# Loading the round count later on the Scalar and Tensor engines, moving the last squares to the Vector engine, and adding filler matmuls in the last expert team

A Trainium2 kernel in raw Bass, reviewed for correctness before it was run.

## The reference

~~~python
import math
import jax, jax.numpy as jnp
from jax import lax
import numpy as np
D_MODEL = 1024
BATCH = 1
SEQ = 512
DEPTH = 1
D_LRU = 1024
LRU_HEADS = 16
LRU_HEAD_DIM = D_LRU // LRU_HEADS
CONV_WIDTH = 4
LRU_C = 8.0
D_POOL = 512
POOL_WINDOWS = (2, 4, 8, 16)
POOL_GROUPS = len(POOL_WINDOWS)
POOL_GROUP_DIM = D_POOL // POOL_GROUPS
D_IN = 2 * D_LRU + D_POOL + 2 * D_MODEL
N_GROUPS = 4
EXPERTS_PER_GROUP = 8
N_EXPERTS = N_GROUPS * EXPERTS_PER_GROUP
TOP_K_EXPERT = 2
D_EXPERT = 512
EXPERT_BLOCK = 256
PLE_DIM = 256
EPS = 1e-6
kernel_name = "hybrid_rglru_pool_hmoe_ple"
def rms_norm(x, g):
    xf = x.astype(jnp.float32)
    y = xf * lax.rsqrt(jnp.mean(xf * xf, axis=-1, keepdims=True) + EPS)
    return (y * g.astype(jnp.float32)).astype(x.dtype)
def causal_depthwise_conv(x, w, b):
    c = x.shape[-1]
    y = lax.conv_general_dilated(x, w[:, None, :].astype(x.dtype), window_strides=(1,),
                                 padding=[(CONV_WIDTH - 1, 0)],
                                 dimension_numbers=('NWC', 'WIO', 'NWC'),
                                 feature_group_count=c)
    return y + b.astype(x.dtype)
def _lin_rec_combine(c1, c2):
    a1, b1 = c1
    a2, b2 = c2
    return a1 * a2, a2 * b1 + b2
def rg_lru(x, w_r, b_r, w_i, b_i, lam):
    bsz, s, _ = x.shape
    xf = x.astype(jnp.float32)
    xh = xf.reshape(bsz, s, LRU_HEADS, LRU_HEAD_DIM)
    r = jax.nn.sigmoid(jnp.einsum('bshi,hij->bshj', xh, w_r.astype(jnp.float32)).reshape(bsz, s, D_LRU) + b_r.astype(jnp.float32))
    i = jax.nn.sigmoid(jnp.einsum('bshi,hij->bshj', xh, w_i.astype(jnp.float32)).reshape(bsz, s, D_LRU) + b_i.astype(jnp.float32))
    log_a = -LRU_C * r * jax.nn.softplus(-lam.astype(jnp.float32))
    a = jnp.exp(log_a)
    mult = jnp.sqrt(-jnp.expm1(2.0 * log_a))
    u = mult * (i * xf)
    _, h = lax.associative_scan(_lin_rec_combine, (a, u), axis=1)
    return h.astype(x.dtype)
def multiscale_pool(x, w_pool, scale):
    bsz, s, _ = x.shape
    xg = x.astype(jnp.float32).reshape(bsz, s, POOL_GROUPS, POOL_GROUP_DIM)
    csum = jnp.cumsum(xg, axis=1)
    pos = jnp.arange(s, dtype=jnp.float32)
    outs = []
    for g, w in enumerate(POOL_WINDOWS):
        c = csum[:, :, g]
        shifted = jnp.pad(c, ((0, 0), (w, 0), (0, 0)))[:, :s]
        count = jnp.minimum(pos + 1.0, float(w))[None, :, None]
        outs.append((c - shifted) / count - xg[:, :, g])
    pooled = jnp.stack(outs, axis=2)
    mixed = jnp.einsum('bsgc,gcd->bsgd', pooled, w_pool.astype(jnp.float32)).reshape(bsz, s, D_POOL)
    return (mixed * scale.astype(jnp.float32)).astype(x.dtype)
def hierarchical_moe(u, w_rg, b_rg, w_re, b_re, w_gate_e, w_up_e, w_down_e):
    n, d = u.shape
    uf = u.astype(jnp.float32)
    group_logits = uf @ w_rg.astype(jnp.float32) + b_rg.astype(jnp.float32)
    g_idx = jnp.argmax(group_logits, axis=-1)
    p_group = jnp.take_along_axis(jax.nn.softmax(group_logits, axis=-1), g_idx[:, None], axis=-1)
    exp_logits = (uf @ w_re.astype(jnp.float32) + b_re.astype(jnp.float32)).reshape(n, N_GROUPS, EXPERTS_PER_GROUP)
    sel = jnp.take_along_axis(exp_logits, g_idx[:, None, None], axis=1)[:, 0]
    top_v, top_i = lax.top_k(sel, TOP_K_EXPERT)
    gates = p_group * jax.nn.softmax(top_v, axis=-1)
    expert_ids = g_idx[:, None].astype(jnp.int32) * EXPERTS_PER_GROUP + top_i.astype(jnp.int32)
    a_tot = n * TOP_K_EXPERT
    flat_e = expert_ids.reshape(-1)
    flat_tok = jnp.repeat(jnp.arange(n, dtype=jnp.int32), TOP_K_EXPERT)
    flat_w = gates.reshape(-1)
    order = jnp.argsort(flat_e)
    e_s = flat_e[order]
    tok_s = flat_tok[order]
    w_s = flat_w[order]
    counts = jnp.bincount(flat_e, length=N_EXPERTS)
    padded = ((counts + EXPERT_BLOCK - 1) // EXPERT_BLOCK) * EXPERT_BLOCK
    pad_end = jnp.cumsum(padded)
    pad_start = pad_end - padded
    start = jnp.cumsum(counts) - counts
    dest = pad_start[e_s] + (jnp.arange(a_tot, dtype=jnp.int32) - start[e_s])
    num_blocks = (a_tot + N_EXPERTS * (EXPERT_BLOCK - 1) + EXPERT_BLOCK - 1) // EXPERT_BLOCK
    rows = num_blocks * EXPERT_BLOCK
    row_tok = jnp.full((rows,), n, dtype=jnp.int32).at[dest].set(tok_s)
    u_pad = jnp.concatenate([u, jnp.zeros((1, d), u.dtype)], axis=0)
    xb = u_pad[row_tok].reshape(num_blocks, EXPERT_BLOCK, d)
    block_expert = jnp.minimum(
        jnp.searchsorted(pad_end, jnp.arange(num_blocks, dtype=jnp.int32) * EXPERT_BLOCK, side='right'),
        N_EXPERTS - 1)
    def expert_block(args):
        xblk, e = args
        h = jax.nn.silu(xblk @ w_gate_e[e]) * (xblk @ w_up_e[e])
        return h @ w_down_e[e]
    y = lax.map(expert_block, (xb, block_expert)).reshape(rows, d)
    contrib = y[dest] * w_s[:, None].astype(y.dtype)
    return jax.ops.segment_sum(contrib, tok_s, num_segments=n)
def setup_inputs(seed: int = 0) -> dict:
    key = jax.random.key(seed)
    ks = jax.random.split(key, 32)
    L, D = DEPTH, D_MODEL
    nrm = lambda k, shape, scale: jax.random.normal(k, shape, jnp.float32) * scale
    a_lo, a_hi = 0.9 ** (1.0 / LRU_C), 0.999 ** (1.0 / LRU_C)
    a0 = jax.random.uniform(ks[9], (L, D_LRU), jnp.float32, a_lo, a_hi)
    return {
        "x": nrm(ks[0], (BATCH, SEQ, D), 1.0),
        "p": nrm(ks[1], (DEPTH, BATCH, SEQ, PLE_DIM), 1.0),
        "norm_mix_g": 1.0 + nrm(ks[2], (L, D), 0.05),
        "w_in": nrm(ks[3], (L, D, D_IN), D ** -0.5),
        "conv_w": nrm(ks[4], (L, CONV_WIDTH, D_LRU), CONV_WIDTH ** -0.5),
        "conv_b": nrm(ks[5], (L, D_LRU), 0.02),
        "w_rg": nrm(ks[6], (L, LRU_HEADS, LRU_HEAD_DIM, LRU_HEAD_DIM), LRU_HEAD_DIM ** -0.5),
        "b_rg": nrm(ks[7], (L, D_LRU), 0.02),
        "w_ig": nrm(ks[8], (L, LRU_HEADS, LRU_HEAD_DIM, LRU_HEAD_DIM), LRU_HEAD_DIM ** -0.5),
        "b_ig": nrm(ks[10], (L, D_LRU), 0.02),
        "lru_lambda": jnp.log(a0) - jnp.log1p(-a0),
        "w_pool": nrm(ks[11], (L, POOL_GROUPS, POOL_GROUP_DIM, POOL_GROUP_DIM), POOL_GROUP_DIM ** -0.5),
        "pool_scale": 1.0 + nrm(ks[12], (L, D_POOL), 0.05),
        "w_up_a": nrm(ks[13], (L, D_LRU, D), D_LRU ** -0.5),
        "w_up_b": nrm(ks[14], (L, D_POOL, D), D_POOL ** -0.5),
        "w_out": nrm(ks[15], (L, D, D), D ** -0.5),
        "norm_ffn_g": 1.0 + nrm(ks[16], (L, D), 0.05),
        "w_router_group": nrm(ks[17], (L, D, N_GROUPS), D ** -0.5),
        "b_router_group": nrm(ks[18], (L, N_GROUPS), 0.01),
        "w_router_expert": nrm(ks[19], (L, D, N_EXPERTS), D ** -0.5),
        "b_router_expert": nrm(ks[20], (L, N_EXPERTS), 0.01),
        "w_gate_e": nrm(ks[21], (L, N_EXPERTS, D, D_EXPERT), D ** -0.5),
        "w_up_e": nrm(ks[22], (L, N_EXPERTS, D, D_EXPERT), D ** -0.5),
        "w_down_e": nrm(ks[23], (L, N_EXPERTS, D_EXPERT, D), D_EXPERT ** -0.5),
        "norm_ple_g": 1.0 + nrm(ks[24], (L, D), 0.05),
        "w_ple": nrm(ks[25], (L, PLE_DIM, D), PLE_DIM ** -0.5),
        "w_ple_gate": nrm(ks[26], (L, D, D), D ** -0.5),
        "final_norm_g": 1.0 + nrm(ks[27], (D,), 0.05),
    }
def reference(x, p, norm_mix_g, w_in, conv_w, conv_b, w_rg, b_rg, w_ig, b_ig, lru_lambda,
              w_pool, pool_scale, w_up_a, w_up_b, w_out, norm_ffn_g,
              w_router_group, b_router_group, w_router_expert, b_router_expert,
              w_gate_e, w_up_e, w_down_e, norm_ple_g, w_ple, w_ple_gate, final_norm_g):
    bsz, s, d = x.shape
    h = x
    for l in range(DEPTH):
        u = rms_norm(h, norm_mix_g[l])
        z = u @ w_in[l]
        xa = z[..., :D_LRU]
        ya = z[..., D_LRU:2 * D_LRU]
        xb = z[..., 2 * D_LRU:2 * D_LRU + D_POOL]
        gate_logits = z[..., 2 * D_LRU + D_POOL:]
        xa = causal_depthwise_conv(xa, conv_w[l], conv_b[l])
        ha = rg_lru(xa, w_rg[l], b_rg[l], w_ig[l], b_ig[l], lru_lambda[l]) * jax.nn.gelu(ya)
        hb = multiscale_pool(xb, w_pool[l], pool_scale[l])
        gates = jax.nn.sigmoid(gate_logits.astype(jnp.float32)).astype(h.dtype)
        merged = gates[..., :d] * (ha @ w_up_a[l]) + gates[..., d:] * (hb @ w_up_b[l])
        h = h + merged @ w_out[l]
        u = rms_norm(h, norm_ffn_g[l])
        moe_out = hierarchical_moe(u.reshape(bsz * s, d), w_router_group[l], b_router_group[l],
                                   w_router_expert[l], b_router_expert[l],
                                   w_gate_e[l], w_up_e[l], w_down_e[l])
        h = h + moe_out.reshape(bsz, s, d)
        u = rms_norm(h, norm_ple_g[l])
        ple_gate = jax.nn.sigmoid((u @ w_ple_gate[l]).astype(jnp.float32)).astype(h.dtype)
        h = h + ple_gate * (p[l] @ w_ple[l])
    return rms_norm(h, final_norm_g)
_drawn_inputs = setup_inputs
def setup_inputs(seed=0):
    import zlib
    import numpy as np
    out = dict(_drawn_inputs(seed))
    spreads = {}
    factors = {'b_rg': 23.68,
     'b_ig': 17.827,
     'b_router_group': 3.137,
     'b_router_expert': 3.835,
     'norm_ple_g': 6.846}
    for name, (base, spread) in spreads.items():
        noise = np.random.default_rng([zlib.crc32(name.encode()), seed]).standard_normal(out[name].shape)
        drawn = base * np.exp(spread * noise) if base else spread * noise
        out[name] = __import__('jax').numpy.asarray(drawn.astype(out[name].dtype))
    for name, factor in factors.items():
        out[name] = (out[name] * factor).astype(out[name].dtype)
    return out
~~~

## The kernel before

This version passed the check below.

Parts that the change does not touch are left out, as marked.

~~~python
from contextlib import ExitStack
import concourse.bass as bass
from concourse import mybir
ALU = mybir.AluOpType
ACT = mybir.ActivationFunctionType
AX = mybir.AxisListType
F32 = mybir.dt.float32
F32R = mybir.dt.float32r
BF16 = mybir.dt.bfloat16
I32 = mybir.dt.int32
U32 = mybir.dt.uint32
P = 128
EPS = 1e-6
LRU_C = 8.0
WINDOWS = (2, 4, 8, 16)
GELU_CUBIC = 0.044715
GELU_SCALE = 1.5957691216057308
SLOTS = 8
SLOT = 4096
LEAD = 9
C = 64
BIG = 1e30
def build(nc, x, p, norm_mix_g, w_in, conv_w, conv_b, w_rg, b_rg, w_ig, b_ig, lru_lambda, w_pool, pool_scale,
          w_up_a, w_up_b, w_out, norm_ffn_g, w_router_group, b_router_group, w_router_expert, b_router_expert,
          w_gate_e, w_up_e, w_down_e, norm_ple_g, w_ple, w_ple_gate, final_norm_g, out):
    _, S, D = x.shape
    TT = S // P
    KD = D // P
    NX = conv_w.shape[2] // P
    NB = w_up_b.shape[1] // P
    NG = b_router_group.shape[1]
    NE = b_router_expert.shape[1]
    PG = NE // NG
    FE = w_gate_e.shape[3]
    KF = FE // P
    KP = p.shape[3] // P
    NL = NG + NE
    HALF = D // 2
    FAR = 4096
    PAIRS = NE // 2
    TEAM = 4
    TEAMS = NE // TEAM
# ... lines 43 to 51 left out
    FIRST_MERGE = 6
    FIRST_UP = 8
    LAG = 2
    FIRST_OUT = len(blocks) - 2
# ... lines 56 to 64 left out
    y_rows = nc.dram_tensor("expert_rows", [2 * S, D], F32, kind="Internal").ap()
    ctx = ExitStack()
    with ctx:
        def sb(name, shape, dt=F32):
            return ctx.enter_context(nc.sbuf_tensor(name, shape, dt))
        def sem(name):
            return ctx.enter_context(nc.semaphore(name))
# ... lines 72 to 76 left out
        PAD = WINDOWS[-1]
        W = PAD + S
# ... lines 79 to 148 left out
        NV = 8 * NX + NB
# ... lines 150 to 189 left out
        bank = [ctx.enter_context(nc.psum_tensor(f"bank{b}", [P, 512], F32)) for b in range(8)]
# ... lines 191 to 318 left out
        PIECES = {LEAD: 3, LEAD + 1: 3, LEAD + 2: 2, LEAD + 3: 2}
        LEFT_LAST = range(5, LEAD)
# ... lines 321 to 371 left out
        LAST = len(gate_parts) - 1
# ... lines 373 to 377 left out
        def _(sp):
            for i in range(TT):
                sp.dma_start(xin[:, i, :], x[0, i * P:(i + 1) * P, :]).then_inc(x_in[i], 16)
            def dense(w, k0, cols):
                return w[0].rearrange("(k p) n -> p k n", p=P)[:, k0:k0 + 4, cols:cols + 512]
            def load_expert(n):
# ... lines 384 to 388 left out
                sp.dma_start(expert_slots[n % LEAD], src).then_inc(slot_full[n % LEAD], 16)
            def load_part(n, first, last, landed_):
                which, e = loads[n]
                src = (w_gate_e, w_up_e, w_down_e)[which][0, e].rearrange("(p k) n -> p (k n)", p=P)
# ... lines 393 to 413 left out
            for n, h in halves:
# ... lines 415 to 422 left out
                if (n, h) == (FIRST_OUT, 1):
                    for i in range(TT):
                        sp.dma_start(h1[:, i, :], x[0, i * P:(i + 1) * P, :]).then_inc(x_back[i], 16)
                    load_expert(0)
            for n in range(1, LEFT_LAST.start):
                sp.wait_ge(tile_done, 4 * (FIRST_OUT if n < 3 else FIRST_OUT + 1))
                load_expert(n)
            sp.wait_ge(first_half_used, 1)
# ... lines 431 to 433 left out
            for n in LEFT_LAST:
                load_part(n, 2, 4, slot_full[n])
            sp.wait_ge(rounds_ready, 1)
            wg = w_ple_gate[0].rearrange("(p k) n -> p k n", p=P)
            def load_gate(step):
# ... lines 439 to 442 left out
            with sp.Fori(0, rounds) as r:
# ... lines 444 to 487 left out
                with sp.Else():
# ... lines 489 to 492 left out
                    load_gate(0)
            sp.wait_ge(row_free, rounds * PAIRS + 2)
            for i in range(TT):
                for k in range(2):
# ... lines 497 to 500 left out
            load_gate(3)
            sp.wait_ge(h1_restored, rounds * TT)
            sp.dma_start(final_gain, final_norm_g.partition_broadcast(P)).then_inc(final_gain_in, 16)
            for q in range(2 * TT - 1):
# ... lines 505 to 510 left out
        def _(pool):
# ... lines 512 to 518 left out
            nc.gpsimd.memset(ident[:, :], 0.0).then_inc(pool_step, 1)
            nc.gpsimd.memset(before[:, :], 1.0).then_inc(pool_step, 1)
            steps = 2
            pool.wait_ge(pool_step, 2)
# ... lines 523 to 525 left out
            nc.gpsimd.affine_select(out=before[:, :], in_=before[:, :], compare_op=ALU.is_gt, fill=0.0, base=0,
                                    pattern=[[1, P]], channel_multiplier=-1).then_inc(const_ready, 1)
            nc.gpsimd.memset(ones[:, :], 1.0).then_inc(const_ready, 1)
            nc.gpsimd.iota(iota[:, :], pattern=[[1, C]], base=0, channel_multiplier=0,
                           allow_small_or_imprecise_dtypes=True).then_inc(const_ready, 1)
            nc.gpsimd.iota(token[:, :], pattern=[[P, TT]], base=-FAR, channel_multiplier=1,
                           allow_small_or_imprecise_dtypes=True).then_inc(const_ready, 1)
            nc.gpsimd.memset(row_base[:, :], float(FAR)).then_inc(const_ready, 1)
            pool.wait_ge(const_ready, 7)
# ... lines 535 to 565 left out
            low(5)
            pool.wait_ge(rounds_ready, 1)
            rounds = pool.value_load(rounds_i[0:1, 0:1], min_val=1, max_val=S // C)
            pool.sem_inc(row_free, 2)
# ... lines 570 to 586 left out
        def _(act):
# ... lines 588 to 669 left out
            def merge_gate(kind, j):
                t = position[kind, j]
                act.wait_ge(tile_done, t + 1)
                if kind == "gb":
                    nc.scalar.activation(gate_b(j), bank[t % 4][:, :], ACT.Sigmoid).then_inc(gate_b_ready, 1)
                else:
                    if j >= 4:
                        act.wait_ge(merged_sum, j - 3)
                    else:
                        act.wait_ge(norm_done, TT)
                    nc.scalar.activation(gate_a(j), bank[t % 4][:, :], ACT.Sigmoid).then_inc(gate_a_ready, 1)
# ... lines 681 to 711 left out
            def row_norm(i):
                after(nc.scalar.activation(junk[:, :], h1[:, i, :], ACT.Square, accum_out=ssq[:, TT + i:TT + i + 1]))
                nc.scalar.activation(std[:, TT + i:TT + i + 1], ssq[:, TT + i:TT + i + 1], ACT.Sqrt, bias=eps[:, 0:1],
                                     scale=1.0 / D).then_inc(row_std_done, 1)
            def copy_row_half(i, h):
# ... lines 717 to 739 left out
            row_norm(TT - 1)
            copy_scores(TT - 1)
            row_high(TT - 1)
            act.wait_ge(gdiff_ready, 1)
            nc.scalar.activation(g4[:, 3, :, :], g4[:, 0, :, :], ACT.Exp).then_inc(gexp_ready, 1)
            act.wait_ge(ediff_ready, 1)
            nc.scalar.activation(t4[:, 7, :], t4[:, 6, :], ACT.Exp).then_inc(eexp_ready, 1)
            def copy_xT(at, k):
                act.wait_ge(xT_psum, at + (k // 2 + 1))
                nc.scalar.activation(xT(k), bank[4 + k // 2][:, k % 2 * TEAM * C:(k % 2 + 1) * TEAM * C], ACT.Copy,
                                     scale=gain_col[:, k:k + 1]).then_inc(xT_ready, 1)
            def sigmoid(n0, m):
                act.wait_ge(factor_ready, n0 + (m + 1))
                act.wait_ge(gate_psum, n0 + (m + 1))
                if m >= 1:
                    act.wait_ge(hT_psum, n0 + m)
                nc.scalar.activation(sig[:, :], bank[2][:, :], ACT.Sigmoid, scale=factor[:, m, 1:2]).then_inc(sig_ready, 1)
            def scale_y(n0, m):
                act.wait_ge(y_psum, n0 + (m + 1))
                act.wait_ge(row_free, n0 + (m + 1))
                nc.scalar.activation(yrow(m)[:, HALF:D], y_bank(m, 1)[:, :], ACT.Copy, scale=factor[:, m, 0:1]).then_inc(y_stored, 1)
            act.wait_ge(rounds_ready, 1)
            rounds = act.value_load(rounds_i[0:1, 0:1], min_val=1, max_val=S // C)
            with act.Fori(0, rounds) as r:
                n0 = act.snap(r * PAIRS)
                for k in range(KD):
                    copy_xT(n0 * 2, k)
                for team in range(TEAMS):
                    sigmoid(n0, 2 * team)
                    if team >= 1:
                        scale_y(n0, 2 * team - 1)
                    sigmoid(n0, 2 * team + 1)
                    if team == 0:
                        scale_y(n0, 0)
                    if team < TEAMS - 1:
                        act.wait_ge(gate_up_psum, n0 + (2 * team + 2))
                        for k in range(KD):
                            copy_xT(n0 * 2 + KD // 2 * (team + 1), k)
                    if team >= 1:
                        scale_y(n0, 2 * team)
                scale_y(n0, PAIRS - 1)
            def gate_high(step):
                h, ks = gate_steps[step]
                act.wait_ge(pg_in[step], 16)
                for k in range(ks.start, ks.stop):
                    ins = nc.scalar.activation(gate_part("high", h)[:, k, :], gate_part("whole", h)[:, k, :], ACT.Copy,
                                               scale=ple_gain_col[:, k:k + 1])
                ins.then_inc(pg_high_ready, 1)
            def copy_ple(q):
# ... lines 789 to 794 left out
            def norm_h2(i):
                act.wait_ge(h2_ready, i + 1)
                norm(2 * TT + i, h1[:, i, :])
            def copy_h2T(i):
                copy_transposed(2 * (TT + i), h2T_high, (4, 5, 6, 7))
                copy_transposed(2 * (TT + i) + 1, h2T_high, (4, 5, 6, 7))
            def gate_sigmoid(q):
                i, _, width = gate_parts[q]
                act.wait_ge(pg_psum, q + 1)
                if q == 0:
                    act.wait_ge(h2_rstd_ready, 1)
                if q >= 2:
                    act.wait_ge(h3_ready, q - 1)
                nc.scalar.activation(psig[:, q % 2, 0:width], gate_bank(q)[:, 0:width], ACT.Sigmoid,
                                     scale=rstd[:, 2 * TT + i:2 * TT + i + 1]).then_inc(pg_sig, 1)
            def first_square(i):
                act.wait_ge(h3_ready, i + 1)
                n = 3 * TT + i
                nc.scalar.activation(y_back(i, 1)[:, 0:HALF], h1[:, i, 0:HALF], ACT.Square,
                                     accum_out=ssq[:, n:n + 1]).then_inc(half_square, 1)
            after(nc.scalar.activation(std[:, 2 * TT:2 * TT + 1], eps[:, :], ACT.Sqrt))
            for q in range(4):
# ... lines 817 to 821 left out
                copy_ple(q)
            copy_h2T(1)
            norm_h2(0)
            norm_h2(1)
            copy_h2T(2)
            act.wait_ge(h2_ready, TT)
            gate_high(2)
            norm_h2(2)
            copy_h2T(3)
            norm_h2(3)
            gate_sigmoid(0)
            gate_high(3)
            for q in range(1, TT):
                gate_sigmoid(q)
                first_square(q - 1)
            first_square(TT - 1)
            def square(q, into):
                i, col0, width = gate_parts[q]
                act.wait_ge(h3_ready, q + 1)
                return nc.scalar.activation(junk[:, col0:col0 + width], h1[:, i, col0:col0 + width], ACT.Square,
                                            accum_out=ssq[:, into:into + 1])
            for q in range(TT, LAST + 1):
                i, n = gate_parts[q][0], 3 * TT + gate_parts[q][0]
                gate_sigmoid(q)
                if q == LAST - 1:
                    square(q, TT).then_inc(half_square, 1)
                    continue
                after(nc.scalar.activation(std[:, n:n + 1], eps[:, :], ACT.Sqrt))
                if q == LAST:
                    act.wait_ge(half_square, TT + 1)
                after(square(q, i))
                act.wait_ge(half_bias, 1 if q < LAST else 2)
                nc.scalar.activation(std[:, n:n + 1], ssq[:, i:i + 1], ACT.Sqrt, bias=rstd[:, i:i + 1],
                                     scale=1.0 / D).then_inc(std_done, 1)
            act.wait_ge(weighted_ready, 1)
            act.wait_ge(last_rstd_ready, 1)
            after(nc.scalar.activation(result(TT - 1)[:, 0:HALF], weighted, ACT.Copy, scale=rstd[:, 4 * TT - 1:4 * TT]))
            act.dma_start(out[0, (TT - 1) * P:TT * P, 0:HALF], result(TT - 1)[:, 0:HALF]).then_inc(stored, 16)
        @block.vector
        def _(dve):
            v = nc.vector
            steps = 0
            def after(ins):
                nonlocal steps
                steps += 1
                ins.then_inc(dve_chain, 1)
                dve.wait_ge(dve_chain, steps)
            def normalise(n, q, src, dst):
                dve.wait_ge(std_done, n + 1)
                after(v.reciprocal(rstd[:, q:q + 1], std[:, q:q + 1]))
                v.scalar_tensor_tensor(out=dst, in0=src, scalar=rstd[:, q:q + 1], in1=gain[:, :], op0=ALU.mult,
                                       op1=ALU.mult).then_inc(norm_done, 1)
            def uT_split(q, high=uT_high, low=uT_low):
# ... lines 875 to 913 left out
            def conv(c):
# ... lines 915 to 917 left out
                for d in (1, 2, 3):
                    ins = v.scalar_tensor_tensor(out=y[:, d:S], in0=z[:, 0:S - d], scalar=tap(3 - d, c), in1=y[:, d:S],
                                                 op0=ALU.mult, op1=ALU.add)
                    if d < 3:
                        after(ins)
                    else:
                        ins.then_inc(conv_done, 1)
            def xc_split(c):
# ... lines 926 to 1081 left out
            after(v.tensor_reduce(t4[:, 0, 0:1], bank[2][:, 4 * NE:5 * NE], AX.X, ALU.max))
            v.tensor_scalar(rounds_i[:, :], t4[:, 0, 0:1], 1.0 / C, 0.5 - 0.5 / C, ALU.mult, ALU.add).then_inc(rounds_ready, 1)
            dve.wait_ge(gexp_ready, 1)
            after(v.tensor_reduce(t4[:, 8, :], g4[:, 3, :, :], AX.X, ALU.add))
# ... lines 1086 to 1118 left out
            def restore(n0, i):
                dve.wait_ge(gate_up_psum, n0 + PAIRS)
                v.tensor_tensor(h1_whole[:, i, :].rearrange("p (q k) -> p k q", k=KD), rows_high(i), rows_low(i),
                                ALU.add).then_inc(h1_restored, 1)
            dve.wait_ge(rounds_ready, 1)
            rounds = dve.value_load(rounds_i[0:1, 0:1], min_val=1, max_val=S // C)
            with dve.Fori(0, rounds) as r:
                n0 = dve.snap(r * PAIRS)
                for team in range(TEAMS):
# ... lines 1128 to 1132 left out
                    if team < TEAMS - 1:
                        make_pick(team + 1)
                    else:
                        make_pick(0, slice(0, 2))
                        make_pick(0, slice(2, TT))
# ... lines 1138 to 1150 left out
            v.tensor_copy(pT[:, 1, :], bank[7][:, :]).then_inc(pT1_ready, 1)
            dve.wait_ge(row_free, rounds * PAIRS + 1)
            dve.wait_ge(h1_restored, rounds * TT)
            def add_choice(i, k):
                dve.wait_ge(y_in[k][i], 16)
                ins = v.tensor_tensor(h1[:, i, :], (h1_whole, h1)[k][:, i, :], y_back(i, k), ALU.add)
                if k == 0:
                    after(ins)
                else:
                    ins.then_inc(h2_ready, 1)
            def add_y(i):
# ... lines 1162 to 1173 left out
            add_y(3)
            split_h2(2)
            gate_low(dve, 2)
            split_h2(3)
            dve.wait_ge(std_done, 2 * TT)
            v.reciprocal(rstd[:, 2 * TT:3 * TT], std[:, 2 * TT:3 * TT]).then_inc(h2_rstd_ready, 1)
            gate_low(dve, 3)
            dve.wait_ge(ple_ready, 2 * TT)
            dve.wait_ge(final_gain_in, 16)
            for q, (i, col0, width) in enumerate(gate_parts):
                cols = slice(col0, col0 + width)
                n = 3 * TT + i
                dve.wait_ge(pg_sig, q + 1)
                after(v.tensor_tensor(psig[:, q % 2, 0:width], psig[:, q % 2, 0:width], ple[:, i, cols], ALU.mult))
                v.tensor_tensor(h1[:, i, cols], h1[:, i, cols], psig[:, q % 2, 0:width], ALU.add).then_inc(h3_ready, 1)
                if q == TT - 1:
                    dve.wait_ge(half_square, TT)
                    v.tensor_scalar(rstd[:, 0:TT], ssq[:, 3 * TT:4 * TT], 1.0 / D, EPS, ALU.mult,
                                    ALU.add).then_inc(half_bias, 1)
                    dve.wait_ge(h3_ready, TT)
                    v.tensor_tensor(weighted, h1[:, i, 0:HALF], final_gain[:, 0:HALF], ALU.mult).then_inc(weighted_ready, 1)
                if q == LAST - 1:
                    dve.wait_ge(half_square, TT + 1)
                    dve.wait_ge(half_bias, 1)
                    v.scalar_tensor_tensor(out=rstd[:, i:i + 1], in0=ssq[:, TT:TT + 1], scalar=1.0 / D, in1=rstd[:, i:i + 1],
                                           op0=ALU.mult, op1=ALU.add).then_inc(half_bias, 1)
                elif q >= TT:
                    dve.wait_ge(h3_ready, q + 1)
                    dve.wait_ge(std_done, 2 * TT + i + 1)
                    ins = v.reciprocal(rstd[:, n:n + 1], std[:, n:n + 1])
                    if q == LAST:
                        ins.then_inc(last_rstd_ready, 1)
                        dve.wait_ge(last_rstd_ready, 1)
                    else:
                        after(ins)
                    for g in range(2):
                        if (q, g) == (LAST, 0):
                            continue
                        part = slice(g * HALF, (g + 1) * HALF)
                        v.scalar_tensor_tensor(out=result(i)[:, part], in0=h1[:, i, part], scalar=rstd[:, n:n + 1],
                                               in1=final_gain[:, part], op0=ALU.mult, op1=ALU.mult).then_inc(final_ready, 1)
        @block.tensor
        def _(pe):
            def mm(*a, **k):
                return nc.tensor.matmul(*a, **k)
            pe.wait_ge(const_ready, 2)
            def transpose_rows(q, src, banks):
                i, h = q // 2, q % 2
                if h == 0:
                    pe.wait_ge(norm_done, i + 1)
                if q % (2 * TT) >= 4:
                    pe.wait_ge(ut_low, q - 3)
                for k in range(4):
                    ins = nc.tensor.transpose(bank[banks[q % 4]][:, k * P:(k + 1) * P],
                                              src[:, i % TT, (4 * h + k) * P:(4 * h + k + 1) * P], ident[:, :])
                ins.then_inc(ut_psum, 1)
            def warm_up(products):
                for _ in range(products):
                    nc.tensor.transpose(bank[2][:, 0:P], ident[:, :], ident[:, :])
            def keep_busy(products):
                for _ in range(products):
                    mm(bank[3][:, 0:P], ones[:, :], before[:, :], start=True, stop=True)
            for q in range(2 * TT):
                if q == 2 * TT - 2:
                    warm_up(7)
                transpose_rows(q, xin, (4, 5, 6, 7))
            pe.wait_ge(small_in, 16 * 6)
            nc.tensor.transpose(bank[3][:, 0:NV], vecs[0:NV, :], ident[0:NV, 0:NV]).then_inc(vec_psum, 1)
            warm_up(11)
            pe.wait_ge(ut_low, 2 * TT)
            def lru_gates(c):
                pe.wait_ge(xc_low_ready, c + 1)
                if c >= 2:
                    pe.wait_ge(i_ready, c - 1)
                if c == 0:
                    pe.wait_ge(diag_low_ready, 1)
                for w in range(2):
                    dst = bank[4 + 2 * (c % 2) + w][:, :]
                    mm(dst, diag_high[:, c, w, :], xc_high(c), start=True, stop=False)
                    mm(dst, diag_low[:, c, w, :], xc_high(c), start=False, stop=False)
                    ins = mm(dst, diag_high[:, c, w, :], xc_low(c), start=False, stop=True)
                ins.then_inc(gates_psum, 1)
            def mix(g):
                pe.wait_ge(pooled, g + 1)
                if g % 2 == 0:
                    pe.wait_ge(i_ready, NX - 1 + g // 2)
                mm(bank[4 + g][:, :], wpool[:, g, :], xbp[:, g, PAD:W], start=True, stop=True).then_inc(mixed, 1)
            def by_k(tile):
                return lambda k: tile[:, k, :]
# ... lines 1263 to 1266 left out
            def transpose_h1(i):
                pe.wait_ge(h1_ready, TT + i + 1)
                for h in range(2):
# ... lines 1270 to 1272 left out
                    for k in range(4):
                        ins = nc.tensor.transpose(bank[4 + q % 3][:, k * P:(k + 1) * P],
                                                  h1[:, i, :].rearrange("p (q k) -> p k q", k=KD)[:, 4 * h + k, :], ident[:, :])
                    ins.then_inc(rows_psum, 1)
            def scores(i):
# ... lines 1278 to 1281 left out
                for k in range(KD):
                    if (i, k) == (TT - 1, KD // 2):
                        pe.wait_ge(last_rows_ready, 1)
                    ins = mm(bank[0][k % 2 * 64:k % 2 * 64 + NL, i * P:(i + 1) * P], wrt[:, k, :], h1T(i)[:, k, :],
                             start=(k < 2), stop=(k >= KD - 2))
                ins.then_inc(scores_psum, 1)
            def logits(i):
                if i == 0:
                    pe.wait_ge(fold_ready, 1)
                pe.wait_ge(scores_ready, i + 1)
                mm(bank[7 if i < 2 else 1][:, i * 64:i * 64 + NL], scoresT(i), fold[0:64 + NL, :],
                   start=True, stop=True).then_inc(logits_psum, 1)
            def places(half):
                pe.wait_ge(routed_ready, 2 * half + 1)
                for i in range(2 * half, 2 * half + 2):
                    dst = bank[2][:, i * NE:(i + 1) * NE]
                    ins = mm(dst, before[:, :], routed_bf[:, i, :], start=True, stop=(i == 0))
                    for j in range(i):
                        ins = mm(dst, ones[:, :], routed_bf[:, j, :], start=False, stop=(j == i - 1))
                if half == 1:
                    for i in range(TT):
                        ins = mm(bank[2][:, 4 * NE:5 * NE], ones[:, :], routed_bf[:, i, :], start=(i == 0), stop=(i == TT - 1))
                ins.then_inc(places_psum, 1)
            for t, (kind, c) in enumerate(tiles):
# ... lines 1306 to 1317 left out
                for g in range(k_tiles // 4):
                    for part in ("high", "low"):
                        for k in range(4 * g, 4 * g + 4):
                            if t % 4 == 0 and k % 4 == 0:
                                if part == "high":
                                    pe.wait_ge(high_ready, halves.index((n, g)) + 1)
                                else:
                                    pe.wait_ge(*lows_at(n, g))
                            if kind == "out" and c > TT and (part, k) == ("high", 4):
# ... lines 1327 to 1332 left out
                            for factor, x_ in enumerate(moving[kind][0:2 if part == "high" else 1]):
# ... lines 1334 to 1337 left out
                                else:
                                    ins = mm(dst, w[:, (t % 4) * P:(t % 4 + 1) * P], x_(k), **flags)
                    if (kind, c, g) == ("out", 2 * TT - 1, 0):
                        ins.then_inc(first_half_used, 1)
# ... lines 1342 to 1349 left out
            def gather_k(dst, k, i, parts=(rows_high, rows_low), **flags):
                for part in parts:
                    ins = mm(dst[:, k % 2 * TEAM * C:(k % 2 + 1) * TEAM * C],
                             part(i)[:, k, :],
                             pick[:, i, :, :].rearrange("p e c -> p (e c)"), start=flags["start"] and part is rows_high,
# ... lines 1355 to 1362 left out
            def gather_info(m):
                for i in range(TT):
                    for e in (2 * m, 2 * m + 1):
                        ins = mm(bank[5][e % 2 * C:(e % 2 + 1) * C, m % 2 * 4:m % 2 * 4 + 3], pick[:, i, e % TEAM, :].bitcast(F32),
                                 info[:, e, i, :], start=(i == 0), stop=(i == TT - 1))
                ins.then_inc(info_psum, 1)
# ... lines 1369 to 1371 left out
            def gate_or_up(r, n0, m, which, midway=None):
# ... lines 1373 to 1379 left out
                for k in range(KD):
                    if which == 0 and m % 2 == 0:
                        pe.wait_ge(xT_ready, n0 * 4 + (4 * m + k + 1))
                    for e in experts:
                        w = wslot(load_of[which, e], KD)
                        ins = mm(bank[2 + which][e % 2 * C:(e % 2 + 1) * C, :], xT(k)[:, e % TEAM * C:(e % TEAM + 1) * C], w[:, k, :],
                                 start=(k == 0), stop=(k == KD - 1))
                    if (m, which, k) in ((0, 0, KD // 4 - 1), (0, 0, KD // 2 - 1), (0, 1, KD // 2 - 1)):
                        ins.then_inc(part_used, 1)
                    if midway and k == KD // 2 - 1:
                        midway()
                ins.then_inc(gate_up_psum if which else gate_psum, 1)
            def down(r, n0, m):
                experts = (2 * m, 2 * m + 1)
                pe.wait_ge(hT_ready, n0 + (m + 1))
                if m < PAIRS - 1:
                    pe.wait_ge(y_stored, n0 * 2 + (2 * m + 2))
                else:
                    pe.wait_ge(xT_ready, n0 * 4 + KD * TEAMS)
                    pe.wait_ge(row_ready, n0 + PAIRS)
                pieces = {PAIRS - 2: {0: 0}, PAIRS - 1: {0: 1, 2: 2}}.get(m, {})
                for k in range(KF):
# ... lines 1402 to 1406 left out
                    for h in range(2):
                        for e in experts:
                            ins = mm(y_bank(m, h)[e % 2 * C:(e % 2 + 1) * C, :], hidden_T(m)[:, k, e % 2 * C:(e % 2 + 1) * C],
                                     wslot(load_of[2, e], KF)[:, k, h * HALF:(h + 1) * HALF], start=(k == 0), stop=(k == KF - 1))
                ins.then_inc(y_psum, 1)
            def transpose_hidden(n0, m):
                pe.wait_ge(hidden_ready, n0 + (m + 1))
                for k in range(KF):
                    ins = nc.tensor.transpose(bank[3][:, k * P:(k + 1) * P], sig[:, :].rearrange("p (q k) -> p k q", k=KF)[:, k, :],
                                              ident[:, :])
                ins.then_inc(hT_psum, 1)
            def team_info(n0, team):
                pe.wait_ge(xT_ready, n0 * 4 + (KD * team + KD))
                pe.wait_ge(row_ready, n0 + 2 * team)
                gather_info(2 * team)
                gather_info(2 * team + 1)
            def gather_next(r, n0, team):
                pe.wait_ge(pick_ready, r * (TEAMS + 1) + (team + 3))
                pe.wait_ge(row_ready, n0 + (2 * team + 2))
                gather()
            pe.wait_ge(const_ready, 7)
            places(0)
            transpose_h1(TT - 1)
            keep_busy(6)
            scores(TT - 1)
            logits(TT - 1)
            rounds = pe.alloc_register("rounds_left")
            with pe.Fori(0, rounds) as r:
                n0 = pe.snap(r * PAIRS)
                pe.wait_ge(y_stored, n0 * 2 + 2)
                pe.wait_ge(pick_ready, r * (TEAMS + 1) + 1)
                pe.wait_ge(rows_high_ready, 2)
                pe.wait_ge(rows_low_ready, 2)
                for k in range(KD):
                    for i in range(2):
                        gather_k(bank[4 + k // 2], k, i, start=(i == 0 and k % 2 == 0), stop=False)
                keep_busy(14)
                places(1)
                keep_busy(12)
                pe.wait_ge(pick_ready, r * (TEAMS + 1) + 2)
                pe.wait_ge(rows_high_ready, TT)
                pe.wait_ge(rows_low_ready, TT - 1)
                for k in range(KD):
                    gather_k(bank[4 + k // 2], k, TT - 2, start=False, stop=False)
                    gather_k(bank[4 + k // 2], k, TT - 1, (rows_high,), start=False, stop=False)
                pe.wait_ge(rows_low_ready, TT)
                for k in range(KD):
                    ins = gather_k(bank[4 + k // 2], k, TT - 1, (rows_low,), start=False, stop=(k % 2 == 1))
                    if k % 2 == 1:
                        ins.then_inc(xT_psum, 1)
                pe.wait_ge(rounds_ready, 1)
                pe.reg_load(rounds, rounds_i[0:1, 0:1])
                gate_or_up(r, n0, 0, 0)
                pe.wait_ge(info_made, 3)
                pe.wait_ge(y_stored, n0 * 2 + 2)
                gather_info(0)
                gather_info(1)
                gate_or_up(r, n0, 0, 1)
                gate_or_up(r, n0, 1, 0, midway=lambda: transpose_hidden(n0, 0))
                gate_or_up(r, n0, 1, 1)
                down(r, n0, 0)
                gather_next(r, n0, 0)
                transpose_hidden(n0, 1)
                for team in range(1, TEAMS):
                    last = team == TEAMS - 1
                    if team >= 2:
                        team_info(n0, team)
                        transpose_hidden(n0, 2 * team - 1)
                    gate_or_up(r, n0, 2 * team, 0)
                    if team == 1:
                        team_info(n0, team)
                    gate_or_up(r, n0, 2 * team, 1)
                    if not last:
                        gather_next(r, n0, team)
                    down(r, n0, 2 * team - 1)
                    transpose_hidden(n0, 2 * team)
                    gate_or_up(r, n0, 2 * team + 1, 0)
                    gate_or_up(r, n0, 2 * team + 1, 1)
                    if not last:
                        down(r, n0, 2 * team)
                transpose_hidden(n0, PAIRS - 1)
                down(r, n0, PAIRS - 2)
                down(r, n0, PAIRS - 1)
            rounds = pe.value_load(rounds_i[0:1, 0:1], min_val=1, max_val=S // C)
            pe.wait_ge(xT_ready, rounds * (KD * TEAMS))
            pe.wait_ge(p_in, 16)
            for i in range(TT):
                for k in range(KP):
                    ins = nc.tensor.transpose(bank[6 + k][:, i * P:(i + 1) * P], p_rows[:, i, k * P:(k + 1) * P], ident[:, :])
            ins.then_inc(pT_psum, 1)
            def transpose_h2(i):
                pe.wait_ge(h2_ready, i + 1)
                for h in range(2):
                    q = 2 * i + h
                    if q >= 4:
                        pe.wait_ge(ut_low, 2 * TT + q - 3)
                    for k in range(4):
                        ins = nc.tensor.transpose(bank[4 + q % 4][:, k * P:(k + 1) * P], h1_by_k(i)[:, 4 * h + k, :], ident[:, :])
                    ins.then_inc(ut_psum, 1)
            def ple_product(q):
# ... lines 1507 to 1509 left out
                for k in range(KP):
                    ins = mm(ple_bank(q)[:, :], pT[:, k, i * P:(i + 1) * P], wple[:, k, h * HALF:(h + 1) * HALF],
                             start=(k == 0), stop=(k == KP - 1))
                ins.then_inc(ple_psum, 1)
            def ple_gate(q):
# ... lines 1515 to 1518 left out
                if q < TT:
                    pe.wait_ge(ple_ready, TT + q + 1)
                elif q < LAST:
                    pe.wait_ge(pg_sig, q - 3)
                cols = slice(i * P, (i + 1) * P)
                for g in range(2):
                    ks = range(g * KD // 2, (g + 1) * KD // 2)
                    for low in range(2):
# ... lines 1527 to 1530 left out
                        for k in ks:
                            if low == 0:
                                for still in (h2T_high, h2T_low):
                                    mm(dst, still[:, k, cols], gate_part("high", h)[:, k, at],
                                       start=(k == 0 and still is h2T_high), stop=False)
                            else:
                                ins = mm(dst, h2T_high[:, k, cols], gate_part("low", h)[:, k, at], start=False,
                                         stop=(k == KD - 1))
                ins.then_inc(pg_psum, 1)
            pe.wait_ge(y_stored, rounds * NE + 2)
            pe.wait_ge(row_ready, rounds * PAIRS)
            pe.wait_ge(pT0_ready, 1)
            pe.wait_ge(pT1_ready, 1)
# ... lines 1544 to 1548 left out
            ple_product(7)
            for q in range(LAST + 1):
                ple_gate(q)
_INS = ["x", "p", "norm_mix_g", "w_in", "conv_w", "conv_b", "w_rg", "b_rg", "w_ig", "b_ig", "lru_lambda", "w_pool",
        "pool_scale", "w_up_a", "w_up_b", "w_out", "norm_ffn_g", "w_router_group", "b_router_group", "w_router_expert",
        "b_router_expert", "w_gate_e", "w_up_e", "w_down_e", "norm_ple_g", "w_ple", "w_ple_gate", "final_norm_g"]
_OUTS = [((1, 512, 1024), "float32")]
def kernel(**inputs):
# ... lines 1557 to 1562 left out
    for name in _INS:
        a = _np.ascontiguousarray(inputs[name])
        arrays[f"in_{name}_dram"] = a
        args.append(nc.dram_tensor(f"in_{name}_dram", a.shape, _mybir.dt.from_np(a.dtype), kind="ExternalInput").ap())
    for i, (shape, dtype) in enumerate(_OUTS):
        dt = _mybir.dt.from_np(_np.dtype(dtype))
        args.append(nc.dram_tensor(f"out_{i}_dram", shape, dt, kind="ExternalOutput").ap())
# ... lines 1570 to 1574 left out
~~~

## The change

The change takes the load of the round count off the path into the expert loop. The Scalar engine now enters its loop with an allocated register and loads it after the first eight `copy_xT` calls, and the Tensor engine loads its own register only after `down(r, n0, 0)`. In the tail, the Vector engine sums the squares of the last two column parts with `accum_out`, so the Scalar engine can issue both remaining sigmoids back to back and preload the Sqrt table. Filler matmuls into bank 7 keep the Tensor engine's clock up while the last team waits for weights.

~~~diff
--- before.py
+++ after.py
@@ -757,14 +757,15 @@
             def scale_y(n0, m):
                 act.wait_ge(y_psum, n0 + (m + 1))
                 act.wait_ge(row_free, n0 + (m + 1))
                 nc.scalar.activation(yrow(m)[:, HALF:D], y_bank(m, 1)[:, :], ACT.Copy, scale=factor[:, m, 0:1]).then_inc(y_stored, 1)
-            act.wait_ge(rounds_ready, 1)
-            rounds = act.value_load(rounds_i[0:1, 0:1], min_val=1, max_val=S // C)
+            rounds = act.alloc_register("rounds_of_act")
             with act.Fori(0, rounds) as r:
                 n0 = act.snap(r * PAIRS)
                 for k in range(KD):
                     copy_xT(n0 * 2, k)
+                act.wait_ge(rounds_ready, 1)
+                act.reg_load(rounds, rounds_i[0:1, 0:1])
                 for team in range(TEAMS):
                     sigmoid(n0, 2 * team)
                     if team >= 1:
                         scale_y(n0, 2 * team - 1)
@@ -839,19 +840,20 @@
                 i, col0, width = gate_parts[q]
                 act.wait_ge(h3_ready, q + 1)
                 return nc.scalar.activation(junk[:, col0:col0 + width], h1[:, i, col0:col0 + width], ACT.Square,
                                             accum_out=ssq[:, into:into + 1])
-            for q in range(TT, LAST + 1):
+            for q in [*range(TT, LAST - 1), LAST]:
                 i, n = gate_parts[q][0], 3 * TT + gate_parts[q][0]
+                if q == LAST:
+                    gate_sigmoid(q - 1)
                 gate_sigmoid(q)
-                if q == LAST - 1:
-                    square(q, TT).then_inc(half_square, 1)
-                    continue
                 after(nc.scalar.activation(std[:, n:n + 1], eps[:, :], ACT.Sqrt))
-                if q == LAST:
-                    act.wait_ge(half_square, TT + 1)
-                after(square(q, i))
-                act.wait_ge(half_bias, 1 if q < LAST else 2)
+                if q < LAST:
+                    after(square(q, i))
+                    act.wait_ge(half_bias, 1)
+                else:
+                    act.wait_ge(half_bias, 2)
+                    act.wait_ge(half_square, TT + 2)
                 nc.scalar.activation(std[:, n:n + 1], ssq[:, i:i + 1], ACT.Sqrt, bias=rstd[:, i:i + 1],
                                      scale=1.0 / D).then_inc(std_done, 1)
             act.wait_ge(weighted_ready, 1)
             act.wait_ge(last_rstd_ready, 1)
@@ -1191,8 +1193,13 @@
                     v.tensor_scalar(rstd[:, 0:TT], ssq[:, 3 * TT:4 * TT], 1.0 / D, EPS, ALU.mult,
                                     ALU.add).then_inc(half_bias, 1)
                     dve.wait_ge(h3_ready, TT)
                     v.tensor_tensor(weighted, h1[:, i, 0:HALF], final_gain[:, 0:HALF], ALU.mult).then_inc(weighted_ready, 1)
+                if q >= LAST - 1:
+                    into = TT if q < LAST else i
+                    dve.wait_ge(h3_ready, q + 1)
+                    v.scalar_tensor_tensor(out=junk[:, cols], in0=h1[:, i, cols], scalar=1.0, in1=h1[:, i, cols], op0=ALU.mult,
+                                           op1=ALU.mult, accum_out=ssq[:, into:into + 1]).then_inc(half_square, 1)
                 if q == LAST - 1:
                     dve.wait_ge(half_square, TT + 1)
                     dve.wait_ge(half_bias, 1)
                     v.scalar_tensor_tensor(out=rstd[:, i:i + 1], in0=ssq[:, TT:TT + 1], scalar=1.0 / D, in1=rstd[:, i:i + 1],
@@ -1229,11 +1236,11 @@
                 ins.then_inc(ut_psum, 1)
             def warm_up(products):
                 for _ in range(products):
                     nc.tensor.transpose(bank[2][:, 0:P], ident[:, :], ident[:, :])
-            def keep_busy(products):
+            def keep_busy(products, spare=3):
                 for _ in range(products):
-                    mm(bank[3][:, 0:P], ones[:, :], before[:, :], start=True, stop=True)
+                    mm(bank[spare][:, 0:P], ones[:, :], before[:, :], start=True, stop=True)
             for q in range(2 * TT):
                 if q == 2 * TT - 2:
                     warm_up(7)
                 transpose_rows(q, xin, (4, 5, 6, 7))
@@ -1429,9 +1436,9 @@
             transpose_h1(TT - 1)
             keep_busy(6)
             scores(TT - 1)
             logits(TT - 1)
-            rounds = pe.alloc_register("rounds_left")
+            rounds = pe.alloc_register("rounds_of_pe")
             with pe.Fori(0, rounds) as r:
                 n0 = pe.snap(r * PAIRS)
                 pe.wait_ge(y_stored, n0 * 2 + 2)
                 pe.wait_ge(pick_ready, r * (TEAMS + 1) + 1)
@@ -1453,10 +1460,8 @@
                 for k in range(KD):
                     ins = gather_k(bank[4 + k // 2], k, TT - 1, (rows_low,), start=False, stop=(k % 2 == 1))
                     if k % 2 == 1:
                         ins.then_inc(xT_psum, 1)
-                pe.wait_ge(rounds_ready, 1)
-                pe.reg_load(rounds, rounds_i[0:1, 0:1])
                 gate_or_up(r, n0, 0, 0)
                 pe.wait_ge(info_made, 3)
                 pe.wait_ge(y_stored, n0 * 2 + 2)
                 gather_info(0)
@@ -1464,24 +1469,30 @@
                 gate_or_up(r, n0, 0, 1)
                 gate_or_up(r, n0, 1, 0, midway=lambda: transpose_hidden(n0, 0))
                 gate_or_up(r, n0, 1, 1)
                 down(r, n0, 0)
+                pe.wait_ge(rounds_ready, 1)
+                pe.reg_load(rounds, rounds_i[0:1, 0:1])
                 gather_next(r, n0, 0)
                 transpose_hidden(n0, 1)
                 for team in range(1, TEAMS):
                     last = team == TEAMS - 1
                     if team >= 2:
                         team_info(n0, team)
                         transpose_hidden(n0, 2 * team - 1)
                     gate_or_up(r, n0, 2 * team, 0)
+                    if last:
+                        keep_busy(24, 7)
                     if team == 1:
                         team_info(n0, team)
                     gate_or_up(r, n0, 2 * team, 1)
                     if not last:
                         gather_next(r, n0, team)
                     down(r, n0, 2 * team - 1)
                     transpose_hidden(n0, 2 * team)
                     gate_or_up(r, n0, 2 * team + 1, 0)
+                    if last:
+                        keep_busy(24, 7)
                     gate_or_up(r, n0, 2 * team + 1, 1)
                     if not last:
                         down(r, n0, 2 * team)
                 transpose_hidden(n0, PAIRS - 1)
~~~

## The check

The check is the build for the chip, then a run in the instruction-level simulator with its race detector on. The run must end, and the outputs must be finite and agree with the reference within bounds. The ways it can end:

A. it passes
B. a data race: two accesses to the same memory (SBUF, PSUM or DRAM) that nothing orders, a PSUM bank conflict among them
C. a semaphore race: a wait that different increments can meet, or an increment or clear that is not ordered with a wait and can change what the wait sees
D. deadlock or hang: instructions wait on each other for ever, whether the build finds the cycle, the simulator stops, or the run times out
E. NaN or inf turns up in an output or on the way
F. wrong values: finite, but they differ from the reference by more than the check allows
G. a read of memory that was never written or still holds another tile's data, or an access out of bounds
H. the build refuses the kernel: no space, an operand or instruction that the hardware rules do not allow, or a check of the builder such as low-precision accumulation
I. the chip stops the program with an error

## The review, before the run

**Loop bound registers.** The Tensor engine already ran `Fori` on a register filled inside the body, and that version passed. The Scalar engine now does the same, with `act.wait_ge(rounds_ready, 1)` before `act.reg_load`, so the read of `rounds_i` is ordered and the bound is set before the back edge. No visible Scalar code after the loop uses `rounds`.

**What the moved waits also ordered.** This is the place that deserves the least trust.
- `places(1)` writes the expert counts to `bank[2][:, 4 * NE:5 * NE]`.
- The Vector engine reads them in `after(v.tensor_reduce(t4[:, 0, 0:1], bank[2][:, 4 * NE:5 * NE], ...))` and only then increments `rounds_ready`.
- `gate_or_up(r, n0, 0, 0)` writes `bank[2 + which]`, which is bank 2. Each half covers columns 0 to 511 with `start=True`, so it covers columns 128 to 159 that the reduce reads.

Before, `pe.wait_ge(rounds_ready, 1)` stood directly ahead of that call. A second path also existed: the Scalar engine waited for `rounds_ready` before `copy_xT`, and the gate matmuls wait for `xT_ready`. The change removes both paths. The Tensor wait now comes after `down(r, n0, 0)`, and the Scalar wait comes after the eight copies.

What remains ahead of the first gate matmul includes `pick_ready` 2, `rows_high_ready`, `rows_low_ready` and `xT_ready`. `info_made` 3 is waited for only after it.

`pick_ready` 2 would cover the reduce only if the second pick were made after it on the Vector engine. The line after `rounds_i` is `dve.wait_ge(gexp_ready, 1)`, the gate softmax. The pick is on the critical path as soon as `places(1)` lands, so it almost certainly precedes the reduce. In that case the read and the overwrite of bank 2 have no order in the first trip. In time the reduce probably finishes first, but no semaphore says so. The PSUM page also counts a Tensor write against a Vector read in one bank and quadrant as a collision.

The omitted head of `gate_or_up` could hold another guard. A wait on the previous sigmoid would be trivially met at `m = 0`, `r = 0`.

**Bank 7 filler.** At m = 14 the gate product waits for `xT_ready` up to `n0 * 4 + 64`, so all 64 copies out of banks 4 to 7 are done before `keep_busy(24, 7)`. Later writers of bank 7 (next-trip gathers, `pT` transposes, perhaps the last `y_bank`) are on the same engine in order. No accumulation group is open there. `ones` and `before` are needed again by `places(1)` on a next trip, so they should be live.

**`half_square`.** The Scalar engine gives 4, and the Vector engine waits for 4 at q = 3. Its own squares then make 5 (waited at q = 7) and 6 (the Scalar engine waits for `TT + 2`). No wait can be met by a wrong increment.

**`junk`.** The Scalar engine last writes it at q = 6, and `after` holds it before the Sqrt that gives `std_done`. The Vector engine waits for that `std_done` at q = 6 before its own writes at q = 7 and 8, which use disjoint columns.

**`ssq`, `rstd`, `h1`.** Column `TT` is read after 5, and column 3 after 6. `half_bias` 2 guards `rstd[:, 3]`. Each square waits for `h3_ready` at `q + 1`.

**`psig` and `std_done`.** `gate_sigmoid(7)` needs `h3_ready` 6 and `gate_sigmoid(8)` needs 7, both reached without either sigmoid. `std_done` still ends at 12, so no cycle appears.

**Numerics.** The sums stay in fp32. The remaining doubt is whether `accum_out` on `scalar_tensor_tensor` adds when `op1` is mult.

Chances: A 29, B 59, C 2, D 2, E 1, F 3, G 1, H 3, I 0.

Forecast: B

## The result

The version failed with a data race.

~~~text
PsumBankConflict: PSUM bank conflict (core 0): PE WRITE(bank2) and the earlier DVE READ(bank2) both use PSUM bank 2, partitions 0-31, and nothing orders them: the earlier instruction is DVE instruction #293 and engine PE is only synchronized with DVE instructions through #292. Two engines may not access one 2048-byte PSUM bank within the same 32-partition quadrant at the same time, reads included and whether or not their bytes overlap (here partitions 0-127 on DVE and 0-63 on PE): the bank is one single-ported RAM per partition and the hardware does not arbitrate. On trn2 the NEFF runs to completion and NRT reports TRAINIUM_NC_ERROR_TYPE_PSUM_COLLISION (NRT_EXEC_COMPLETED_WITH_ERR, code 1004), a colliding read can return corrupted data and a colliding Activation or DVE write is mostly dropped; measured for every pairing of a PE write, an Activation read or write and a DVE read or write in one block, clean across quadrants and across banks. Order the two with a semaphore wait, or put them on different banks. (neuron-cc's scheduler fences such pairs, in a pass concourse does not run; Tile serializes the accesses to each PSUM bank.)
Prior Instruction I-2256 : DVE TensorReduce out=[dt.float32@t4_set:[[48, 128], [1, 1]]] in=[dt.float32@bank2_set+128:[[512, 128], [1, 32]]] op=AluOpType.max axis=AxisListType.X  update:S[dve_chain]++1
Current Instruction I-4540 :  PE Matmult wait:S[xT_ready]>=R[PE_tmp_4537] out=[dt.float32@bank2_set:[[512, 64], [1, 512]]] in=[dt.float32@ring_set:[[32768, 128], [1, 512]], dt.float32@gain_set:[[1024, 128], [1, 64]]] start_tensor_calc=True stop_tensor_calc=False tile_size=(128, 64) tile_position=(0, 0) 
~~~

## The repair

A later version passed the same check. Against the failing version:

~~~diff
--- before.py
+++ after.py
@@ -1455,28 +1455,28 @@
                 pe.wait_ge(rows_low_ready, TT - 1)
                 for k in range(KD):
                     gather_k(bank[4 + k // 2], k, TT - 2, start=False, stop=False)
                     gather_k(bank[4 + k // 2], k, TT - 1, (rows_high,), start=False, stop=False)
                 pe.wait_ge(rows_low_ready, TT)
                 for k in range(KD):
                     ins = gather_k(bank[4 + k // 2], k, TT - 1, (rows_low,), start=False, stop=(k % 2 == 1))
                     if k % 2 == 1:
                         ins.then_inc(xT_psum, 1)
+                pe.wait_ge(rounds_ready, 1)
                 gate_or_up(r, n0, 0, 0)
                 pe.wait_ge(info_made, 3)
                 pe.wait_ge(y_stored, n0 * 2 + 2)
                 gather_info(0)
                 gather_info(1)
                 gate_or_up(r, n0, 0, 1)
                 gate_or_up(r, n0, 1, 0, midway=lambda: transpose_hidden(n0, 0))
                 gate_or_up(r, n0, 1, 1)
                 down(r, n0, 0)
-                pe.wait_ge(rounds_ready, 1)
                 pe.reg_load(rounds, rounds_i[0:1, 0:1])
                 gather_next(r, n0, 0)
                 transpose_hidden(n0, 1)
                 for team in range(1, TEAMS):
                     last = team == TEAMS - 1
                     if team >= 2:
                         team_info(n0, team)
                         transpose_hidden(n0, 2 * team - 1)
                     gate_or_up(r, n0, 2 * team, 0)
~~~

## Which parts matter

Each of these was run through the same check:

- only the part of the repair at lines 1464 to 1464 (from `gate_or_up(r, n0, 0, 0)`) of the failing version: passed the check
- only the part of the repair at lines 1473 to 1473 (from `pe.wait_ge(rounds_ready, 1)`) of the failing version: failed with a data race, as before

## Why

**The two accesses.** `places(1)` writes the expert counts to `bank[2][:, 4 * NE:5 * NE]`. The router has 32 experts, so these are columns 128 to 159. The Vector engine reads them once, before its loop, in `after(v.tensor_reduce(t4[:, 0, 0:1], bank[2][:, 4 * NE:5 * NE], AX.X, ALU.max))`. The message names this instruction: a TensorReduce with input `bank2_set+128` and count 32, DVE instruction #293.

The other side is a Tensor matmul. In `gate_or_up` the destination is `bank[2 + which][e % 2 * C:(e % 2 + 1) * C, :]`, so the gate product (`which` 0) writes bank 2. One expert covers 64 partitions and 512 columns. The message shows that shape, with `start_tensor_calc=True` (k = 0), a wait on `xT_ready` and partitions 0-63 (the even expert). In the printed part of `gate_or_up`, that wait is emitted only for `which == 0 and m % 2 == 0`.

**Which call.** In the failing version every gate product with m of 2 or more follows `pe.wait_ge(rounds_ready, 1)` in code order, and so does every later trip. The only gate product with an even m ahead of that wait is `gate_or_up(r, n0, 0, 0)` of the first trip.

**What ordered them before.** `after` makes the Vector engine wait for the reduce through `dve_chain`. The `v.tensor_scalar` that follows then increments `rounds_ready`, so `rounds_ready` at 1 means the read has finished. The version before held the Tensor engine on that semaphore directly ahead of the call.

A second path ran through the Scalar engine. It waited for `rounds_ready` before its loop, and only then ran the `copy_xT` calls whose `xT_ready` the matmul needs.

**What the change did.** It took both waits off the paths that lead to the matmul. The Tensor wait went behind `down(r, n0, 0)`, and the Scalar wait went behind the eight copies. The waits looked as if they served only the load of the loop bound, but they also guarded the reuse of bank 2. The waits that remain reach Vector instruction #292, one short of the reduce.

**The repair.** The added `pe.wait_ge(rounds_ready, 1)` ahead of `gate_or_up(r, n0, 0, 0)` removes the fault. That part alone passed. It is a cure, because the semaphore is raised only after the reduce has completed. The reduce runs once, so on later trips the wait is already met.

Deleting the later wait has nothing to do with the cure: that part alone failed as before. With the earlier wait in place the later one is redundant, since both are on the Tensor engine and the `reg_load` follows either.

The late `reg_load` calls on both engines, the Scalar engine's moved wait, the bank 7 filler and the moved squares all stay in the passing version. None of them needs to be undone once the Tensor wait is back. Putting only the Scalar wait back ahead of `copy_xT` would restore the other path; not run.

**Not settled.** Which instruction #292 is does not appear, nor by which semaphore the Tensor engine knows of it. Nothing shows how close in time the two accesses came.

## On a chip

Yes, if the two accesses meet in time, which nothing shown measures. The page "PSUM — Partial Sum Buffer" says that a Tensor write against a Vector read in one bank and quadrant raises a collision error (status 1004) and that the read mostly gets wrong data. By the code, the matmul also overwrites columns 128 to 159, so the reduce could yield a wrong round count.

## The review in hindsight

The review was right in both the letter and the cause. The deciding step was to ask what the moved waits had ordered besides the register load: "The change removes both paths." It followed bank 2 from `places(1)` through the reduce to `bank[2 + which]`, counted the shared columns, and listed waits still ahead of the first gate matmul.

Its main inferred link was that the second pick "almost certainly precedes the reduce". The message supports the result, since the Tensor engine is synchronised only through #292, but it does not say that #292 is a pick.

"In time the reduce probably finishes first" rests on no measurement and was not needed for the forecast.

## What to carry to other kernels

When a wait is moved later, list everything the engine does between its old and its new place, and what other engines start because of it, and check each access there against the accesses that the semaphore showed to be finished. A wait placed in front of a register load may also be the only guard on a PSUM bank. If two engines give up a wait on the same semaphore in one change, check that a direct or relayed path remains. Under PSUM's rule, check by bank and quadrant, because disjoint columns do not help.
